# A change to a kernel

A Trainium2 kernel in raw Bass. Each change is traced through the code before it is run; then its result is given, and at the end why.

## The inputs

From the reference program:

~~~python
D_MODEL = 2048
BATCH = 1
SEQ = 512
DEPTH = 2
CHUNK = 64
N_MEM = 256
N_EVEN = (DEPTH + 1) // 2
N_ODD = DEPTH // 2
EPS = 1e-6
A_HEADS = 8
A_HEAD_DIM = 128
A_WIDTH = A_HEADS * A_HEAD_DIM
A_CONV = 4
B_HEADS = 8
B_QK_DIM = 64
B_QK_WIDTH = B_HEADS * 2 * B_QK_DIM
B_V_DIM = 2 * B_QK_DIM
B_WIDTH = B_HEADS * B_V_DIM
Q_BLOCK = 128
ROPE_THETA = 10000.0
C_WIDTH = D_MODEL
C_CONV = 3
M_HEADS = 4
M_HEAD_DIM = 128
M_WIDTH = M_HEADS * M_HEAD_DIM
AB_SIZES = (3 * A_WIDTH, A_WIDTH, A_HEADS, A_HEADS, B_QK_WIDTH, B_QK_WIDTH, B_WIDTH, B_WIDTH)
AB_IN = 4 * A_WIDTH + 2 * A_HEADS + 2 * B_QK_WIDTH + 2 * B_WIDTH
AB_OUT = A_WIDTH + B_WIDTH
kernel_name = 'hybrid_gdn_diffattn_shortconv_trunk'
_drawn_inputs = setup_inputs
def setup_inputs(seed: int = 0) -> dict:
    key = jax.random.key(seed)
    ks = jax.random.split(key, 22)
    f32 = jnp.float32
    def normal(k, shape, scale):
        return jax.random.normal(k, shape, f32) * scale
    def gain(k, shape):
        return 1.0 + normal(k, shape, 0.05)
    dt = jnp.exp(jax.random.uniform(ks[10], (N_EVEN, A_HEADS), f32, math.log(1e-3), math.log(1e-1)))
    return {
        'x': normal(ks[0], (BATCH, SEQ, D_MODEL), 1.0),
        'mem': normal(ks[1], (BATCH, N_MEM, D_MODEL), 1.0),
        'norm_pre': gain(ks[2], (DEPTH, D_MODEL)),
        'norm_post': gain(ks[3], (DEPTH, D_MODEL)),
        'xattn_norm_pre': gain(ks[4], (DEPTH, D_MODEL)),
        'xattn_norm_post': gain(ks[5], (DEPTH, D_MODEL)),
        'mem_norm': gain(ks[6], (DEPTH, D_MODEL)),
        'ab_w_in': normal(ks[7], (N_EVEN, D_MODEL, AB_IN), D_MODEL ** -0.5),
        'a_conv': normal(ks[8], (N_EVEN, A_CONV, 3 * A_WIDTH), A_CONV ** -0.5),
        'a_A_log': jnp.log(jax.random.uniform(ks[9], (N_EVEN, A_HEADS), f32, 1.0, 16.0)),
        'a_dt_bias': jnp.log(jnp.expm1(dt)),
        'a_out_norm': gain(ks[11], (N_EVEN, A_HEAD_DIM)),
        'b_lambda': normal(ks[12], (N_EVEN, 4, B_QK_DIM), 0.1),
        'b_out_norm': gain(ks[13], (N_EVEN, B_V_DIM)),
        'ab_w_out': normal(ks[14], (N_EVEN, AB_OUT, D_MODEL), AB_OUT ** -0.5),
        'c_w_in': normal(ks[15], (N_ODD, D_MODEL, 4 * C_WIDTH), D_MODEL ** -0.5),
        'c_conv': normal(ks[16], (N_ODD, C_CONV, C_WIDTH), C_CONV ** -0.5),
        'c_w_out': normal(ks[17], (N_ODD, C_WIDTH, D_MODEL), C_WIDTH ** -0.5),
        'm_w_q': normal(ks[18], (DEPTH, D_MODEL, 2 * M_WIDTH), D_MODEL ** -0.5),
        'm_w_kv': normal(ks[19], (DEPTH, D_MODEL, 2 * M_WIDTH), D_MODEL ** -0.5),
        'm_w_o': normal(ks[20], (DEPTH, M_WIDTH, D_MODEL), M_WIDTH ** -0.5),
    }
def setup_inputs(seed=0):
    import zlib
    import numpy as np
    out = dict(_drawn_inputs(seed))
    spreads = {}
    factors = {}
    for name, (base, spread) in spreads.items():
        noise = np.random.default_rng([zlib.crc32(name.encode()), seed]).standard_normal(out[name].shape)
        drawn = base * np.exp(spread * noise) if base else spread * noise
        out[name] = jnp.asarray(drawn.astype(out[name].dtype))
    for name, factor in factors.items():
        out[name] = (out[name] * factor).astype(out[name].dtype)
    return out
~~~

## The kernel

This version passes the check below. Parts that the changes do not touch are left out, as marked.

~~~python
import concourse.bass as bass
import concourse.mybir as mybir
import math
from contextlib import ExitStack
import numpy as np
F32, F32R = mybir.dt.float32, mybir.dt.float32r
ALU, ACT, AX = mybir.AluOpType, mybir.ActivationFunctionType, mybir.AxisListType
P = 128
T, D, MEM = 512, 2048, 256
KT = D // P
TT = T // P
EPS = 1e-6
HEADS, HD = 8, 128
QK = 64
MH = 4
CH = 64
LAM_INIT = 0.8 - 0.6 * math.exp(0.0)
AB_B = 4 * 1024 + 2 * HEADS
RAW_SLOTS, SPLIT_SLOTS = 4, 4
CW = 4 * 256
NEG = -1e30
BASE = 16
# ... lines 23 to 25 left out
C_KV, P_KV = C_AB + 16 * AB_ITERS, P_AB + 4 * AB_ITERS
C_OUT0, P_OUT0 = C_KV + 32, P_KV + 6
C_Q0, P_Q0 = C_OUT0 + 32, P_OUT0 + 8
# ... lines 29 to 35 stand in the diff
_at = 0
for _name, _width in (("ident", P), ("cumsum", P), ("suffix", P), ("half0", P), ("half1", P), ("causal", P),
# ... lines 38 to 52 left out
        self.sem, self.book, self.n, self.i = sem, book, 0, 0
    def round(self, i):
        self.n, self.i = 0, i
    def did(self, name=None):
        self.n += 1
        if name is not None:
            self.book[name] = self.n
        self.book["/"] = max(self.book.get("/", 0), self.n)
        return self.sem, 1
# ... lines 62 to 73 left out
    at_, total = [0.0], sum(weights.get(n, weights.get(n[0], 1.0)) for n in names[:-1])
# ... lines 75 to 78 left out
    at_ = [first]
# ... lines 80 to 106 left out
def opening_chunk(c):
    return (c % 2, 4 * (c // 2)) if c < 8 else (c // 4, 4 * (c % 4))
def kv_chunk(l, c):
    return (c // 4, 4 * (c % 4)) if c < 8 else (2 + c % 2, 4 * ((c - 8) // 2))
def opening_done(j):
# ... lines 112 to 125 stand in the diff
    return 12 * q + ("p1", "v5a", "v5", "C11", "C22a", "C22", "base_a", "base", "C12a", "C12", "C21a", "C21").index(name) + 1
def hops_at(names, slots, lo, hi):
    return [n for n, s in zip(names, slots) if lo <= s < hi]
def build(nc, books, dram):
    ctx = ExitStack()
    with ctx:
        sb = lambda name, width, dt=F32: ctx.enter_context(nc.sbuf_tensor(name, [P, width], dt))
        sem = lambda name: ctx.enter_context(nc.semaphore(name))
        steps = lambda name: Steps(sem(name), books.setdefault(name, {}))
        X = sb("residual", KT * T)
        X_at = nc.sbuf_base - 4 * KT * T
        H_both = sb("input_hi_lo", 2 * KT * T, F32R)
        H_hi, H_lo = H_both[:, 0:KT * T], H_both[:, KT * T:2 * KT * T]
        raw = sb("weights_raw", RAW_SLOTS * CW)
        w_hi = sb("weights_hi", SPLIT_SLOTS * CW, F32R)
        w_hi_at = nc.sbuf_base - 4 * SPLIT_SLOTS * CW
        w_lo = sb("weights_lo", SPLIT_SLOTS * CW, F32R)
# ... lines 143 to 151 left out
        work = sb("work", work_w)
        work_at = nc.sbuf_base - 4 * work_w
        turned_x = nc.alloc_sbuf_tensor_at("turned_first", [P, KT * T], F32R, offset=X_at)
        turned_y = nc.alloc_sbuf_tensor_at("turned_third", [P, KT * T // 2], F32R, offset=work_at)
        raw_a12 = nc.alloc_sbuf_tensor_at("weights_a12", [P, CW], F32, offset=w_hi_at + 4 * S_SLOTS * CW)
        raw_s3 = nc.alloc_sbuf_tensor_at("weights_s3", [P, CW], F32, offset=w_lo_at + 4 * S_SLOTS * CW)
        acc = [ctx.enter_context(nc.psum_tensor(f"acc{n}", [P, T], F32)) for n in range(4)]
        m01 = ctx.enter_context(nc.psum_tensor("m01", [P, 2, T], F32))
# ... lines 160 to 165 left out
        at = [0]
# ... lines 167 to 213 left out
        Y, acc_sq, cq, cz = wk(KT * T, 0), wk(T), wk(MH * T), wk(MH * T)
        assert wk.end <= kv_at
        sqt, rs_sq = cq[:, 0:2 * T], acc_sq
# ... lines 217 to 222 left out
        uu, cu, cv, bb = cq[:, 0:2 * T], cq[:, 2 * T:4 * T], cz[:, 0:2 * T], cz[:, 2 * T:4 * T]
        y_at = lambda n: Y[:, (KEPT_Y + 2 * (n % 4)) * T:(KEPT_Y + 2 * (n % 4) + 2) * T]
        y_tile = lambda k: Y[:, k * T:(k + 1) * T]
        dst = lambda j: (uu, cu, bb, bb)[j]
        corner_of = lambda j, f, h: dst(j)[:, f * T + h * HT:f * T + (h + 1) * HT]
        p1, v5, base = const[:, P:P + HT], t_v5[:, :], kept_base
# ... lines 229 to 243 stand in the diff
                both = H_both.rearrange("p (a k n) -> p a k n", a=2, n=T)[:, :, k, h * HT:(h + 1) * HT]
            return both, both[:, 0, :]
        s_bank = lambda q, pos: ((m01[:, 0, :], m01[:, 1, :], m23[:, 0, :]),
                                 (m23[:, 1, :], acc[2], acc[3]))[q % 2][S_BANK[pos]][:, 0:T]
        high_half, low_half = (lambda t: t[:, 0:HT]), (lambda t: t[:, HT:T])
        bank = lambda pair, n, width=T: acc[2 * (pair % 2) + n][:, 0:width]
# ... lines 250 to 258 left out
        xt = lambda k: X[:, bass.ds(k * T, T)]
        yt = lambda k: Y[:, bass.ds(k * T, T)]
# ... lines 261 to 268 left out
        hi_ready, lo_ready, chunk_used = sem("hi_ready"), sem("lo_ready"), sem("chunk_used")
        acc_free = sem("acc_free")
        blocks_out, blocks_in, inverse_out, inverse_in = (sem(n) for n in ("blocks_out", "blocks_in", "inverse_out", "inverse_in"))
        const_set = sem("const_set")
        decay_out, decay_in = sem("decay_out"), sem("decay_in")
        s_in = {(r, n): sem(f"wino_{r}_{n}_in") for r in ("r0", "r1", "r2") for n in range(2)}
        a22_in, s3_in = sem("wino_a22_in"), sem("wino_s3_in")
        s_sum = {name: sem(f"wino_{name}_summed") for name in ("S1", "S2", "S3", "S4")}
# ... lines 277 to 283 stand in the diff
        GM, GA, GV, GG = steps("delta_mm"), steps("delta_act"), steps("delta_vec"), steps("delta_pool")
        BM, BA, BV, BG = steps("attn_mm"), steps("attn_act"), steps("attn_vec"), steps("attn_pool")
        MM, MA, MV, MG = steps("mem_mm"), steps("mem_act"), steps("mem_vec"), steps("mem_pool")
        OA, OG = steps("outproj_act"), steps("outproj_pool")
        ZA, ZV = steps("split_act"), steps("split_vec")
        NM, NA, NV, NG = steps("norm_mm"), steps("norm_act"), steps("norm_vec"), steps("norm_pool")
# ... lines 290 to 292 left out
        WA, WV = steps("wino_act"), steps("wino_vec")
        YA, YV = steps("last_in_act"), steps("last_in_vec")
        FM, FA, FV, FG = steps("final_mm"), steps("final_act"), steps("final_vec"), steps("final_pool")
        block = ctx.enter_context(nc.Block())
        LAYERS_Q, LAYERS_O, P_Q, P_O = (C_Q0, C_Q1), (C_O0, C_O1), (P_Q0, P_Q1), (P_O0, P_O1)
        @block.sync
        def _(sp):
            sp.dma_start(par[:, :], dram["parameters"]).then_inc(params_in, 16)
            def load(w, block, g, n=0):
                if isinstance(n, int):
                    g, n = g + 16 * n, 0
                if g >= RAW_SLOTS:
                    sp.wait_ge(lo_ready, 16 * n + g - RAW_SLOTS + 1)
                c = g % RAW_SLOTS
                sp.dma_start(raw[:, c * CW:(c + 1) * CW], w[bass.ds(P * block, P), :]).then_inc(raw_in[c], 16)
# ... lines 308 to 367 left out
            for l in range(2):
                for c in range(16):
                    j, kt0 = kv_chunk(l, c)
                    load(dram["m_w_kv"], 16 * l + 4 * j + kt0 // 4, C_KV + 16 * l + c)
            for n in range(8):
                load_pair(dram["ab_w_out"], 4 * n, C_OUT0 + 4 * n)
                if n == 0:
                    for k in range(KT):
# ... lines 376 to 382 stand in the diff
                    load(dram["m_w_o"], 8 * l + n, LAYERS_O[l] + n)
            cross_loads(0)
            conv_sections = (0, 2, 1, 3)
            for c in range(16):
                j, kt0 = opening_chunk(c)
                load(dram["c_w_in"], 32 * conv_sections[j] + kt0 // 4, C_C + c)
                if c in (9, 11):
                    for k in range(8 * (c // 11), 8 * (c // 11) + 8):
# ... lines 391 to 430 stand in the diff
                if q % 4 == 2 and n < 4:
# ... lines 432 to 455 stand in the diff
                    .then_inc(gain_in, 16)
            cross_loads(1)
            for t in range(TT):
                for f in range(4):
                    sp.wait_ge(*(FG("z33") if (f, t) == (3, 3) else FV(f"z{f}{t}")))
                    sp.dma_start(dram["out"][t * P:(t + 1) * P, f * T:(f + 1) * T], token_y(f, t)).then_inc(out_done, 16)
            sp.wait_ge(out_done, 16 * 4 * TT)
        @block.scalar
        def _(act):
            is_split = set()
            def split(g, n=0):
                if isinstance(n, int):
                    g, n = g + 16 * n, 0
                    if g >= CHUNKS or g in is_split:
                        return
                    is_split.add(g)
                c, s = g % RAW_SLOTS, g % SPLIT_SLOTS
                act.wait_ge(raw_in[c], 16 * (g // RAW_SLOTS + 1) + 16 * (16 // RAW_SLOTS) * n)
                if g >= SPLIT_SLOTS:
                    act.wait_ge(chunk_used, 16 * n + g - SPLIT_SLOTS + 1)
                act.activation(w_hi[:, s * CW:(s + 1) * CW], raw[:, c * CW:(c + 1) * CW], ACT.Copy)\
                    .then_inc(hi_ready, 1)
# ... lines 478 to 737 left out
            def out_phase(r, c0, p0, per):
                OA.round(r)
                for n in range(8):
                    for c in range(per):
                        split(c0 + per * n + c + 1)
                        if c == 0 and n:
                            out_square(r, n - 1, p0 + n - 1)
                for c in (1, 2):
                    split(c0 + 8 * per + c)
                out_square(r, 7, p0 + 7)
# ... lines 748 to 799 left out
            def s_split(i):
                q, name = i // 7, S_ORDER[i % 7]
                if name == "A22":
                    act.wait_ge(a22_in, 16 * (q + 1))
                elif name in ("A11", "A12"):
# ... lines 805 to 812 stand in the diff
                act.activation(w_hi[:, s * CW:(s + 1) * CW], s_source(q, name), ACT.Copy).then_inc(s_hi, 1)
            def turned_high(b, n):
                if n == 0:
                    act.wait_ge(turn_in, 4 * b + 2)
                    to, of = four(turned_x, 4 * b, 0), before_first(b)
                elif n == 1:
                    act.wait_ge(turn_in, 4 * b + 4)
# ... lines 820 to 828 left out
            def scaled(kt):
                act.wait_ge(x_kept, 16 * KT)
                act.wait_ge(*NV("lo15", 1))
                for k in (kt, kt + 8):
                    act.activation(xt(k), xt(k), ACT.Copy, scale=pcol("norm_pre", KT + k)).then_inc(turn_scaled, 1)
# ... lines 834 to 836 left out
            def conv_first():
# ... lines 838 to 849 left out
                act.wait_ge(chunk_used, C_C + 16)
                act.wait_ge(acc_free, 2 * (P_C + 3))
                act.wait_ge(*VV("used2", 0))
# ... lines 853 to 885 stand in the diff
                        turned_high(s - 1, 3)
                    if s == 2:
                        z_tanh(n - 1)
                    if s == 17:
                        act.wait_ge(*WV("scaled", r))
# ... lines 891 to 899 left out
            def last_input(first, end):
                for k in OUT1_ORDER[first:end]:
# ... lines 902 to 904 left out
                    else:
                        act.wait_ge(s_used, S_CHUNKS)
                        act.wait_ge(y_back[k], 16)
                    act.activation(H_hi[:, k * T:(k + 1) * T], y_tile(k), ACT.Copy).then_inc(*YA.did(f"hi{k}"))
# ... lines 909 to 911 left out
            split(C_OUT1 + 2)
            z_tanh(7)
# ... lines 914 to 920 stand in the diff
                for u, (f, t) in enumerate(LAST_UNITS):
# ... lines 922 to 938 left out
        def _(pe):
# ... lines 940 to 1208 left out
            def ss_part(part, first, final):
                for t in range(TT):
                    last = pe.matmul(M[0][:, t:t + 1], part[:, t * P:(t + 1) * P], ones, start=first and t == 0,
                                     stop=final, skip_group_check=True)
                return last
# ... lines 1214 to 1233 left out
            def two_chunks(g, pair, ready):
                for half in range(2):
                    for n in range(2):
# ... lines 1237 to 1240 left out
                        for kt in (2 * half, 2 * half + 1):
                            pe.wait_ge(*ready(kt))
                            x = slice(kt * T, (kt + 1) * T)
                            for j in range(2):
                                o = s * CW + kt * 256 + j * P
                                pe.matmul(bank(pair + n, j), w_hi[:, o:o + P], H_hi[:, x], start=kt == 0, stop=False)
                                pe.matmul(bank(pair + n, j), w_hi[:, o:o + P], H_lo[:, x], start=False, stop=False)
                                last = pe.matmul(bank(pair + n, j), w_lo[:, o:o + P], H_hi[:, x], start=False, stop=kt == 3)
                        if half == 1:
# ... lines 1250 to 1256 stand in the diff
                    for c in range(per):
                        if n == 7 and c == per - 1:
                            last_chunk(c0 + per * n + c, p0 + n, 4 * c, 4 * per - 1, r)
                        else:
                            chunk(c0 + per * n + c, p0 + n, at[c], 4 * per - 1, ready=ready if n == 0 else None, first_kt=at[0])
            def norm(r):
                pe.wait_ge(*OA("s14", r))
# ... lines 1264 to 1392 left out
            conv_group(0, first=True)
            def wino_product(q, pos):
# ... lines 1395 to 1429 stand in the diff
        @block.vector
        def _(dve):
            TTO, STT, TS = dve.tensor_tensor, dve.scalar_tensor_tensor, dve.tensor_scalar
            is_split = set()
            def split(g, n=0):
                if isinstance(n, int):
                    g, n = g + 16 * n, 0
                    if g >= CHUNKS or g in is_split:
                        return
                    is_split.add(g)
                c, s = g % RAW_SLOTS, g % SPLIT_SLOTS
                dve.wait_ge(hi_ready, 16 * n + g + 1)
                TTO(w_lo[:, s * CW:(s + 1) * CW], raw[:, c * CW:(c + 1) * CW],
                    w_hi[:, s * CW:(s + 1) * CW].bitcast(F32), ALU.subtract).then_inc(lo_ready, 1)
# ... lines 1444 to 1833 left out
            def out_phase(r, c0, p0, per):
                def take(n):
                    if n < 7:
                        dve.wait_ge(chunk_used, done_at(p0 + n))
                    for j in range(2):
                        if n == 7:
                            dve.wait_ge(*(OA("s15", r) if j else NM("last0", r)))
                        dve.tensor_copy(yt(2 * n + j), bank(p0 + n, j)).then_inc(acc_free, 1)
                for n in range(8):
                    for c in range(per):
                        split(c0 + per * n + c + 1)
                        if c == 0 and n:
                            take(n - 1)
                for c in (1, 2):
                    split(c0 + 8 * per + c)
                take(7)
            def norm(r):
# ... lines 1851 to 1862 left out
                def scaled(k):
                    STT(out=yt(k), in0=yt(k), scalar=pcol(post, layer * KT + k), in1=M[1], op0=ALU.mult, op1=ALU.mult)\
                        .then_inc(*NV.did(f"y{k}"))
                def whole(k):
                    dve.wait_ge(*NV(f"y{k}", r))
                    TTO(xt(k), xt(k), yt(k), ALU.add).then_inc(*NV.did(f"x{k}"))
# ... lines 1869 to 1872 left out
                def low(k):
                    dve.wait_ge(*(NA(f"hi{k}", r) if k > 1 else NV.last()))
# ... lines 1875 to 1884 stand in the diff
                whole(1)
# ... lines 1886 to 2056 left out
            def s_split(i):
                q, name, s = i // 7, S_ORDER[i % 7], s_slot(i)
                dve.wait_ge(s_hi, i + 1)
                TTO(w_lo[:, s * CW:(s + 1) * CW], s_source(q, name), w_hi[:, s * CW:(s + 1) * CW].bitcast(F32), ALU.subtract)\
                    .then_inc(s_lo, 1)
            def weight_sum(q, name):
                r0, r1, r2 = (s_raw[r][q % 2] for r in ("r0", "r1", "r2"))
                if name == "S2":
                    dve.wait_ge(s_sum["S1"], 16 * (q + 1))
                    TTO(r0, r0, r2, ALU.add).then_inc(s_sum["S2"], 1)
                else:
                    dve.wait_ge(s_sum["S2"], q + 1)
                    TTO(r1, r1, r0, ALU.add).then_inc(s_sum["S4"], 1)
# ... lines 2070 to 2088 left out
            def conv_first():
# ... lines 2090 to 2112 left out
                for i in range(S_SLOTS):
                    s_split(i)
# ... lines 2115 to 2123 stand in the diff
                if pos == 0:
                    dve.wait_ge(s_p1, q + 1)
                    TTO(p1, low, p1, ALU.add).then_inc(s_ev, 1)
                elif pos == 2:
                    dve.wait_ge(s_ev, evacs(q, "p1"))
                    TTO(v5, high, p1, ALU.add).then_inc(s_ev, 1)
                    dve.wait_ge(s_ev, evacs(q, "v5a"))
# ... lines 2131 to 2219 left out
            split(C_OUT1 + 2)
            finish(7, 3)
# ... lines 2222 to 2229 stand in the diff
        @block.gpsimd
        def _(pool):
# ... lines 2232 to 2270 left out
                    power(stat, powed, 4).then_inc(*BG.did(f"pow{h}"))
            pool.wait_ge(*GM("fb", 3))
# ... lines 2273 to 2280 stand in the diff
                pool.wait_ge(s3_in, 16 * (q + 1))
                pool.dma_start(s_s3(q), quarter(0), accum_op=ALU.add).then_inc(s_sum["S3"], 16)
                pool.wait_ge(s_in["r2", q % 2], 16 * (q // 2 + 1))
                pool.dma_start(s_raw["r2"][q % 2], quarter(3), accum_op=ALU.add).then_inc(s_sum["S1"], 16)
            for r in range(3):
# ... lines 2286 to 2289 left out
                elif r == 2:
                    pool.wait_ge(*WV("cb", 6))
                else:
# ... lines 2293 to 2301 stand in the diff
                for k in range(KT):
# ... lines 2303 to 2308 stand in the diff
                if r == 1:
                    for q in range(S_PAIRS):
# ... lines 2311 to 2313 left out
                pool.tensor_tensor(powed[:, t:t + 1], stat[:, t:t + 1], minus_half[:, 0:1], ALU.pow).then_inc(*FG.did(f"pow{t}"))
            pool.wait_ge(*FA("y33"))
# ... lines 2316 to 2322 stand in the diff
            return c0 + per * (pair - p0 + 1)
def shape_constants():
# ... lines 2325 to 2344 left out
def kernel(x, mem, norm_pre, norm_post, xattn_norm_pre, xattn_norm_post, mem_norm, ab_w_in, a_conv, a_A_log,
# ... lines 2346 to 2354 left out
    by_block = lambda w: w.reshape(-1, 4, P, w.shape[1] // 256, 256).transpose(3, 0, 2, 1, 4).reshape(-1, CW)
    def by_quarter(w):
# ... lines 2357 to 2362 stand in the diff
              "parameters": np.ascontiguousarray(parameters), "lambda": np.ascontiguousarray(everywhere(b_lambda)),
# ... lines 2364 to 2370 stand in the diff
        nc = bacc.Bacc("TRN2", target_bir_lowering=False, num_devices=1, dynamic_dma_scratch_size=1024)
        dram = {n: nc.dram_tensor("in_" + n, a.shape, F32, kind="ExternalInput").ap() for n, a in arrays.items()}
        dram["out"] = nc.dram_tensor("out", (T, D), F32, kind="ExternalOutput").ap()
        dram["blocks"] = nc.dram_tensor("diagonal_blocks", (64, BASE * BASE), F32, kind="Internal").ap()
        dram["decays"] = nc.dram_tensor("decay_rows", (4 * HEADS, P), F32, kind="Internal").ap()
        dram["x_kept"] = nc.dram_tensor("residual_kept", (KT, P, T), F32, kind="Internal").ap()
        dram["y_kept"] = nc.dram_tensor("conv_kept", (KEPT_Y, P, T), F32, kind="Internal").ap()
        dram["inverses"] = nc.dram_tensor("block_inverses", (BASE, 64 * BASE), F32, kind="Internal").ap()
# ... lines 2379 to 2381 left out
~~~

## The check

Each version is built for the chip and then run in the instruction-level simulator with its race detector on. The run must end, and the outputs must be finite and agree with the reference within bounds. A version can fail by a data race, a semaphore race, a deadlock, NaN or inf, wrong values, a read of memory that it has not written, or a refusal by the build. The simulator fills memory that was never written with NaN and refuses most reads of bytes that still belong to an earlier tile. The race detector takes semaphore waits and drains, with what follows from them, as order. Queue order serves between TensorE's matmuls and transposes, except in the row-tile case below; on another engine it does not order a compute instruction's write after an earlier compute instruction's read, whatever the distance. It also counts as data races, when nothing orders them, two engines on one PSUM bank and 32-partition quadrant, reads included; two matmuls from different row tiles of one tiling mode into one bank and quadrant; and two Pool instructions in which different Q7 cores both read or both write the same 16 partitions, the cores being counted from each operand's start partition. A wait on an engine's compute instruction covers its earlier compute instructions. Most reads of SBUF or PSUM bytes last written under another tensor's name are refused, padding included.

## Change 1, to the kernel above

~~~diff
--- before.py
+++ after.py
@@ -29,7 +29,7 @@
 C_O0, P_O0 = C_Q0 + 16, P_Q0 + 4
 C_C, P_C = C_O0 + 8, P_O0 + 8
 C_OUT1, P_OUT1 = C_C + 16, P_C + 4
-C_Q1, P_Q1 = C_OUT1 + 32, P_OUT1 + 8
+C_Q1, P_Q1 = C_OUT1 + 8, P_OUT1 + 2
 C_O1, P_O1 = C_Q1 + 16, P_Q1 + 4
 CHUNKS = C_O1 + 8
 CONST = {}
@@ -112,14 +112,17 @@
     return 7 + j if j < 2 else 4 * (j + 1)
 S_ORDER = ("A11", "S3", "S1", "A12", "S2", "S4", "A22")
 S_BANK, S_FRESH = (0, 1, 2, 0, 1, 2, 1), (0, 1, 2, 5)
-S_PAIRS = 28
+S_PAIRS, OUT_PAIRS = 28, 6
 S_CHUNKS = 7 * S_PAIRS
+S_ALL = 7 * (S_PAIRS + OUT_PAIRS)
 S_SLOTS = 3
 HT = T // 2
 OUT1_TILES = (8, 0, 4, 12)
 OUT1_ORDER = (8, 9, 10, 11, 0, 1, 2, 3, 4, 5, 6, 7, 12, 13, 14, 15)
 KEPT_Y = 8
 SUMS_AT, HIGHS_AT, LOWS_AT = {9: 0, 13: 1}, {10: 0, 13: 1}, {11: 0, 14: 1}
+def run_of(q):
+    return (0, S_PAIRS, C_C) if q < S_PAIRS else (S_PAIRS, S_PAIRS + OUT_PAIRS, C_OUT1 - 8)
 def s_slot(i):
     return (i + 2) % S_SLOTS
 def evacs(q, name):
@@ -229,15 +232,22 @@
         v7 = const[:, P + HT:P + HT + T]
         s_raw = {"r0": (raw[:, 0:CW], raw[:, CW:2 * CW]), "r2": (raw[:, 2 * CW:3 * CW], raw[:, 3 * CW:4 * CW]),
                  "r1": (mv[:, 0:CW], raw_a12[:, :]), "r3": (mk[:, 0:CW], mk[:, 0:CW])}
-        s_s3 = lambda q: raw[:, CW:2 * CW] if q == 0 else raw_s3[:, :]
+        s_s3 = lambda q: raw[:, CW:2 * CW] if q in (0, S_PAIRS) else raw_s3[:, :]
         home = {"A11": "r0", "S2": "r0", "S1": "r2", "A12": "r1", "S4": "r1", "A22": "r3"}
         s_source = lambda q, name: s_s3(q) if name == "S3" else s_raw[home[name]][q % 2]
         four = lambda t, k, h: t.rearrange("p (k n) -> p k n", n=T)[:, k:k + 4, h * HT:(h + 1) * HT]
         fourths = lambda b: Y[:, 10 * T + 4 * b * HT:10 * T + 4 * (b + 1) * HT].rearrange("p (k n) -> p k n", n=HT)
+        turned_o = nc.alloc_sbuf_tensor_at("turned_third_out", [P, KT * T // 2], F32R, offset=work_at + 4 * (KT + 1) * T)
+        third_out = work[:, (KT + 1) * T:(KT + 9) * T]
+        fourths_out = lambda b: Y[:, 4 * T:6 * T].rearrange("p (k n) -> p k n", n=HT) if b else four(Y, 8, 0)
+        sq_out = lambda k: (Y[:, (14 + k % 2) * T:(15 + k % 2) * T] if k < 12 else cq[:, (k % 2) * T:(k % 2 + 1) * T])
+        out_corner = lambda n, f, h: Y[:, (2 * n + f) * T + h * HT:(2 * n + f) * T + (h + 1) * HT]
+        corner = lambda q, f, h: corner_of(q % 4, f, h) if q < S_PAIRS else out_corner(q - S_PAIRS + 2, f, h)
         before_first, before_second, before_third = (lambda b, k=k, t=t: four(t, 4 * b + k, 1) for k, t in ((0, X), (8, X), (0, Y)))
-        def moving(pos, kt):
+        def moving(q, pos, kt):
             if pos in (1, 2, 4):
-                tile_, k = ((turned_y, kt), (turned_x, kt), (turned_x, kt + 8))[(1, 2, 4).index(pos)]
+                third = turned_y if q < S_PAIRS else turned_o
+                tile_, k = ((third, kt), (turned_x, kt), (turned_x, kt + 8))[(1, 2, 4).index(pos)]
                 both = tile_[:, k * T:(k + 1) * T].rearrange("p (a n) -> p a n", a=2)
             else:
                 k, h = ((kt, 0), (kt + 8, 0), (kt + 8, 1), (kt, 1))[(0, 3, 5, 6).index(pos)]
@@ -277,7 +287,7 @@
         s_hi, s_lo, s_used = (sem(f"wino_{n}") for n in ("hi", "lo", "used"))
         s_p1, s_p7, s_c11, s_ev = (sem(f"wino_{n}") for n in ("p1", "p7", "c11", "evacuated"))
         turn_scaled, turn_in, turn_hi, turn_lo = (sem(f"turned_{n}") for n in ("scaled", "sums", "hi", "lo"))
-        x_kept, y_kept, x_back = sem("x_kept"), sem("y_kept"), sem("x_back")
+        x_kept, y_kept, x_back, x_back2 = (sem(n) for n in ("x_kept", "y_kept", "x_back", "x_back2"))
         y_back = [sem(f"y_back{k}") for k in range(KEPT_Y)]
         SM, SA, SV, SG = steps("start_mm"), steps("start_act"), steps("start_vec"), steps("start_pool")
         EA, EV = steps("evac_act"), steps("evac_vec")
@@ -376,7 +386,7 @@
                         sp.wait_ge(*ZV(f"lo{k}"))
                         sp.dma_start(xt(k), dram["x"][k]).then_inc(reloaded, 16)
             def cross_loads(l):
-                for c in range(16):
+                for c in range(4 * l, 16):
                     j, kt0 = opening_chunk(c)
                     load(dram["m_w_q"], 16 * l + 4 * j + kt0 // 4, LAYERS_Q[l] + c)
                 for n in range(8):
@@ -391,40 +401,49 @@
                         sp.wait_ge(*(NG(f"x{k}", 1) if k > 1 else NV(f"x{k}", 1)))
                         sp.dma_start(dram["x_kept"][k], xt(k)).then_inc(x_kept, 16)
             def s_load(q, at, home_, sem_):
-                block = 4 * (8 * conv_sections[q % 4] + q // 4 + 1) + at
-                sp.dma_start(home_, dram["c_w_in"][P * block:P * (block + 1), :]).then_inc(sem_, 16)
+                if q < S_PAIRS:
+                    w, block = dram["c_w_in"], 4 * (8 * conv_sections[q % 4] + q // 4 + 1) + at
+                else:
+                    w, block = dram["c_w_out"], 4 * (q - S_PAIRS + 2) + at
+                sp.dma_start(home_, w[P * block:P * (block + 1), :]).then_inc(sem_, 16)
             def s_loads(q):
-                if q == 0:
-                    sp.wait_ge(lo_ready, C_C + 14)
+                first, _, base = run_of(q)
+                new = q - first
+                if new == 0:
+                    sp.wait_ge(lo_ready, base + 14)
                     s_load(q, 2, s_s3(q), s3_in)
-                if q < 2:
-                    sp.wait_ge(lo_ready, C_C + 15 + q)
+                if new < 2:
+                    sp.wait_ge(lo_ready, base + 15 + new)
                 else:
                     sp.wait_ge(s_lo, 7 * (q - 2) + 3)
                     sp.wait_ge(s_sum["S2"], q - 1)
                 s_load(q, 2, s_raw["r2"][q % 2], s_in["r2", q % 2])
-                if q == 0:
-                    sp.wait_ge(lo_ready, C_C + 13)
-                elif q == 1:
-                    sp.wait_ge(s_lo, 2)
+                if new == 0:
+                    sp.wait_ge(lo_ready, base + 13)
+                elif new == 1:
+                    sp.wait_ge(s_lo, 7 * first + 2)
                 else:
                     sp.wait_ge(s_lo, 7 * (q - 2) + 5)
                     sp.wait_ge(s_sum["S4"], q - 1)
                 s_load(q, 0, s_raw["r0"][q % 2], s_in["r0", q % 2])
                 if q == 0:
                     sp.wait_ge(*CM("o3", 0))
-                elif q == 1:
-                    sp.wait_ge(chunk_used, C_C + 16)
+                elif new == 1:
+                    sp.wait_ge(chunk_used, base + 16)
                     s_load(q, 2, s_s3(q), s3_in)
-                else:
+                elif new > 1:
                     sp.wait_ge(s_lo, 7 * (q - 2) + 6)
                 s_load(q, 1, s_raw["r1"][q % 2], s_in["r1", q % 2])
-                if q > 1:
+                if new > 1:
                     sp.wait_ge(s_lo, 7 * (q - 1) + 2)
                     s_load(q, 2, s_s3(q), s3_in)
                 if q:
                     sp.wait_ge(s_lo, 7 * q)
                 s_load(q, 3, s_raw["r3"][0], a22_in)
+            def after_pairs(end, c):
+                q = end - 2 + c % 2
+                sp.wait_ge(s_lo, 7 * q + (5 if c < 2 else 3))
+                sp.wait_ge(s_sum["S4" if c < 2 else "S2"], q + 1)
             for q in range(S_PAIRS):
                 s_loads(q)
                 n = q // 4
@@ -432,24 +451,31 @@
                     sp.wait_ge(*WV("y", n))
                     sp.dma_start(dram["y_kept"][2 * n:2 * n + 2].rearrange("k p n -> p k n"),
                                  y_at(n).rearrange("p (k n) -> p k n", k=2)).then_inc(y_kept, 16)
-            for n in range(8):
+            for n in range(2):
                 for c in (0, 2, 1, 3) if n == 0 else range(4):
                     if n == 0:
-                        q = S_PAIRS - 2 + c % 2
-                        sp.wait_ge(s_lo, 7 * q + (5 if c < 2 else 3))
-                        sp.wait_ge(s_sum["S4" if c < 2 else "S2"], q + 1)
+                        after_pairs(S_PAIRS, c)
                     load(dram["c_w_out"], 4 * n + OUT1_TILES[c] // 4, C_OUT1 + 4 * n + c)
                     if (n, c) == (0, 2):
                         sp.wait_ge(s_used, 7 * (S_PAIRS - 1) + 2)
                         sp.wait_ge(y_kept, 16 * 4)
                         for k in range(KEPT_Y):
                             sp.dma_start(y_tile(k), dram["y_kept"][k]).then_inc(y_back[k], 16)
-                if n == 0:
-                    sp.wait_ge(s_used, 7 * (S_PAIRS - 1) + 5)
+            for q in range(S_PAIRS, S_PAIRS + OUT_PAIRS):
+                s_loads(q)
+            for c in (0, 2, 1, 3):
+                j, kt0 = opening_chunk(c)
+                after_pairs(S_PAIRS + OUT_PAIRS, c)
+                load(dram["m_w_q"], 16 + 4 * j + kt0 // 4, C_Q1 + c)
+                if c == 2:
                     sp.wait_ge(x_kept, 16 * KT)
-                    for k in range(KT):
+                    sp.wait_ge(s_used, S_ALL - 7 + 3)
+                    for k in range(8):
                         sp.dma_start(xt(k), dram["x_kept"][k]).then_inc(x_back, 16)
-            sp.wait_ge(s_lo, S_CHUNKS)
+            sp.wait_ge(s_used, S_ALL - 7 + 5)
+            for k in range(8, KT):
+                sp.dma_start(xt(k), dram["x_kept"][k]).then_inc(x_back2, 16)
+            sp.wait_ge(s_lo, S_ALL)
             sp.wait_ge(*CM("o3", 0))
             for n, home in enumerate((mk, mv)):
                 sp.dma_start(home[:, 0:2 * T], dram["gain_row"][:, 2 * n * T:2 * (n + 1) * T].broadcast_to([P, 2 * T]))\
@@ -805,8 +831,9 @@
                     act.wait_ge(s_in[home[name], q % 2], 16 * (q // 2 + 1))
                 else:
                     act.wait_ge(s_sum[name], 16 * (q + 1) if name in ("S1", "S3") else q + 1)
-                if i < S_SLOTS:
-                    act.wait_ge(chunk_used, C_C + 13 + s_slot(i))
+                first, _, base_ = run_of(q)
+                if i < 7 * first + S_SLOTS:
+                    act.wait_ge(chunk_used, base_ + 13 + s_slot(i))
                 else:
                     act.wait_ge(s_used, i - S_SLOTS + 1)
                 s = s_slot(i)
@@ -853,33 +880,35 @@
                 for k in range(2):
                     act.activation(bb[:, k * T:(k + 1) * T], bank(P_C + 3, k), ACT.Copy).then_inc(acc_free, 1)
             conv_first()
+            def product_copy(i, ready):
+                q, pos = divmod(i, 7)
+                if pos == 1:
+                    act.wait_ge(s_used, i)
+                    if q:
+                        act.wait_ge(s_ev, evacs(q - 1, "C21"))
+                    act.activation(p1, high_half(s_bank(q, 0)), ACT.Copy).then_inc(s_p1, 1)
+                elif pos == 2:
+                    act.wait_ge(s_used, i)
+                    if q:
+                        act.wait_ge(s_ev, evacs(q - 1, "base"))
+                    act.activation(v7, s_bank(q, 1), ACT.Copy).then_inc(s_p7, 1)
+                elif pos == 4:
+                    act.wait_ge(s_used, i)
+                    for sem_, at_ in ready:
+                        act.wait_ge(sem_, at_)
+                    act.activation(corner(q, 0, 0), high_half(s_bank(q, 3)), ACT.Copy).then_inc(s_c11, 1)
             def wino_group(n):
                 r = n - 1
                 WA.round(r)
                 for s in range(28):
-                    i, q = 28 * r + s, 4 * r + s // 7
-                    j = s // 7
-                    if s % 7 == 1:
-                        act.wait_ge(s_used, i)
-                        if q:
-                            act.wait_ge(s_ev, evacs(q - 1, "C21"))
-                        act.activation(p1, high_half(s_bank(q, 0)), ACT.Copy).then_inc(s_p1, 1)
-                    if s % 7 == 2:
-                        act.wait_ge(s_used, i)
-                        if q:
-                            act.wait_ge(s_ev, evacs(q - 1, "base"))
-                        act.activation(v7, s_bank(q, 1), ACT.Copy).then_inc(s_p7, 1)
-                    if s % 7 == 4:
-                        act.wait_ge(s_used, i)
-                        if j == 3:
-                            act.wait_ge(*WV("cb", r))
-                        elif j == 2:
-                            act.wait_ge(*WV("y", r))
-                        elif r:
-                            act.wait_ge(*WV("cu" if j == 0 else "conv", r - 1))
-                        else:
-                            act.wait_ge(acc_free, 2 * (P_C + 4))
-                        act.activation(corner_of(j, 0, 0), high_half(s_bank(q, 3)), ACT.Copy).then_inc(s_c11, 1)
+                    i, j = 28 * r + s, s // 7
+                    if j == 3:
+                        ready = [WV("cb", r)]
+                    elif j == 2:
+                        ready = [WV("y", r)]
+                    else:
+                        ready = [WV("cu" if j == 0 else "conv", r - 1) if r else (acc_free, 2 * (P_C + 4))]
+                    product_copy(i, ready)
                     if i and i + 2 < S_CHUNKS:
                         s_split(i + 2)
                     if n == 1 and s in (1, 2):
@@ -914,7 +943,62 @@
             last_input(8, 12)
             split(C_OUT1 + 3)
             last_input(12, 16)
-            out_phase(2, C_OUT1, P_OUT1, 4)
+            def turned_high_out(b, n):
+                if n == 0:
+                    act.wait_ge(turn_in, 8 + 4 * b + 2)
+                    to, of = four(turned_x, 4 * b, 0), before_first(b)
+                elif n == 1:
+                    act.wait_ge(turn_in, 8 + 4 * b + 3)
+                    to, of = four(turned_x, 4 * b + 8, 0), before_second(b)
+                elif n == 2:
+                    act.wait_ge(turn_in, 8 + 4 * b + 1)
+                    to, of = four(turned_o, 4 * b, 0), four(third_out, 4 * b, 1)
+                else:
+                    act.wait_ge(turn_in, 16)
+                    act.wait_ge(chunk_used, C_OUT1 + 8)
+                    to, of = four(H_hi, 4 * b, 1), fourths_out(b)
+                act.activation(to, of, ACT.Copy, scale=-1.0 if n == 1 else 1.0).then_inc(turn_hi, 1)
+            def out_squares(k, ready):
+                act.wait_ge(*ready)
+                if k > 1:
+                    act.wait_ge(*OG(f"a{k - 2}", 2))
+                act.activation(sq_out(k), yt(k), ACT.Square).then_inc(*OA.did(f"s{k}"))
+            def wino_out():
+                OA.round(2)
+                split(C_OUT1 + 4)
+                for n in (2, 0, 1):
+                    turned_high_out(0, n)
+                split(C_OUT1 + 5)
+                for k in (0, 1):
+                    out_squares(k, (acc_free, 2 * P_OUT1 + k + 1))
+                split(C_OUT1 + 6)
+                for n in (2, 0, 1):
+                    turned_high_out(1, n)
+                split(C_OUT1 + 7)
+                for i in range(S_CHUNKS, S_CHUNKS + S_SLOTS):
+                    s_split(i)
+                for i in range(S_CHUNKS, S_ALL):
+                    q, pos = divmod(i, 7)
+                    n = q - S_PAIRS + 2
+                    product_copy(i, [(turn_lo, 16)] + ([OG("a11", 2)] if n == 7 else []))
+                    if i > S_CHUNKS and i + 2 < S_ALL:
+                        s_split(i + 2)
+                    if n == 2 and pos in (1, 2):
+                        turned_high_out(pos - 1, 3)
+                    if pos in (2, 3):
+                        k = 2 * n - 4 + pos
+                        if n == 7 and pos == 2:
+                            act.wait_ge(s_used, S_ALL - 7 + 2)
+                        out_squares(k, (acc_free, 2 * (P_OUT1 + 2)) if n == 2 else (s_ev, evacs(q - 1, "C21")))
+                    if i >= S_ALL - 2:
+                        act.wait_ge(s_used, i)
+                        split(C_Q1 + i - S_ALL + 2)
+                q = S_PAIRS + OUT_PAIRS - 1
+                out_squares(14, (s_ev, evacs(q, "C12")))
+                out_squares(15, (s_ev, evacs(q, "C21")))
+                act.wait_ge(s_used, S_ALL)
+                split(C_Q1 + 2)
+            wino_out()
             norm(2)
             cross(1)
             def last_projection():
@@ -1250,7 +1334,7 @@
                             last.then_inc(chunk_used, 1)
             def out_phase(r, c0, p0, per, ready):
                 NM.round(r)
-                at = OUT1_TILES if r == 2 else (0, 4, 8, 12)
+                at = (0, 4, 8, 12)
                 if per == 1:
                     two_chunks(c0, p0, ready)
                 for n in range(0 if per > 1 else 2, 8):
@@ -1395,35 +1479,46 @@
                 i = 7 * q + pos
                 s, out = s_slot(i), s_bank(q, pos)
                 pe.wait_ge(s_hi, i + 1)
+                first = run_of(q)[0]
                 if pos in (0, 1, 2):
                     if q == 0:
                         pe.wait_ge(*SV("rs_sq"))
-                    elif q == 1:
-                        pe.wait_ge(acc_free, 2 * (P_C + 4))
-                    else:
+                    elif q - first == 1:
+                        pe.wait_ge(acc_free, 2 * (P_C + 4) if q == 1 else 2 * (P_OUT1 + 2))
+                    if q > 1:
                         pe.wait_ge(s_ev, evacs(q - 2, ("C11", "C21", "C12")[pos]))
                 elif pos == 4:
                     pe.wait_ge(s_p7, q + 1)
                 else:
                     pe.wait_ge(s_ev, evacs(q, {3: "p1", 5: "v5", 6: "C22"}[pos]))
                 for kt in range(8):
-                    if q == 0 and pos in (1, 2, 4):
-                        pe.wait_ge(turn_lo, 3 * (kt // 4) + (1, 2, 4).index(pos) + 1)
-                    elif q == 0 and pos == 6:
-                        pe.wait_ge(turn_lo, 6 + kt // 4 + 1)
+                    turned = 8 * (q // S_PAIRS)
+                    if q == first and pos in (1, 2, 4):
+                        pe.wait_ge(turn_lo, turned + 3 * (kt // 4) + (1, 2, 4).index(pos) + 1)
+                    elif q == first and pos == 6:
+                        pe.wait_ge(turn_lo, turned + 6 + kt // 4 + 1)
                     o = s * CW + kt * P
-                    pe.matmul(out.rearrange("p (a n) -> p a n", a=2), w_hi[:, o:o + P], moving(pos, kt)[0],
+                    pe.matmul(out.rearrange("p (a n) -> p a n", a=2), w_hi[:, o:o + P], moving(q, pos, kt)[0],
                               start=kt == 0 and pos in S_FRESH, stop=False, skip_group_check=True)
                 pe.wait_ge(s_lo, i + 1)
                 for kt in range(8):
                     o = s * CW + kt * P
-                    last = pe.matmul(high_half(out), w_lo[:, o:o + P], moving(pos, kt)[1], start=False, stop=kt == 7,
+                    last = pe.matmul(high_half(out), w_lo[:, o:o + P], moving(q, pos, kt)[1], start=False, stop=kt == 7,
                                      skip_group_check=True)
                 last.then_inc(s_used, 1)
             for q in range(S_PAIRS):
                 for pos in range(7):
                     wino_product(q, pos)
-            out_phase(2, C_OUT1, P_OUT1, 4, lambda kt: YV(f"lo{kt}"))
+            NM.round(2)
+            for n in range(2):
+                for c in range(4):
+                    chunk(C_OUT1 + 4 * n + c, P_OUT1 + n, OUT1_TILES[c], KT - 1,
+                          ready=(lambda kt: YV(f"lo{kt}")) if n == 0 else None, first_kt=OUT1_TILES[0])
+            for q in range(S_PAIRS, S_PAIRS + OUT_PAIRS):
+                for pos in range(7):
+                    wino_product(q, pos)
+            pe.wait_ge(*OG("a13", 2))
+            ss_part(acc_sq, True, False).then_inc(*NM.did("last0"))
             norm(2)
             cross(1, 2)
             last_projection()
@@ -1875,10 +1970,10 @@
                     STT(out=H_lo[:, k * T:(k + 1) * T], in0=xt(k), scalar=pcol(pre, next_layer * KT + k),
                         in1=H_hi[:, k * T:(k + 1) * T].bitcast(F32), op0=ALU.mult, op1=ALU.subtract)\
                         .then_inc(*NV.did(f"lo{k}"))
-                dve.wait_ge(acc_free, 2 * (P_OUT0 + 8, P_O0 + 8, P_OUT1 + 8, P_O1 + 8)[r])
+                dve.wait_ge(acc_free, 2 * (P_OUT0 + 8, P_O0 + 8, P_OUT1 + 2, P_O1 + 8)[r])
+                scaled(0)
                 if r == 2:
-                    dve.wait_ge(x_back, 16 * KT)
-                scaled(0)
+                    dve.wait_ge(x_back, 16 * 8)
                 whole(0)
                 scaled(1)
                 scaled(2)
@@ -2115,9 +2210,9 @@
                 dve.wait_ge(*VV.last())
             conv_first()
             def evacuate_product(q, pos):
-                j, out = q % 4, s_bank(q, pos)
+                out = s_bank(q, pos)
                 high, low = high_half(out), low_half(out)
-                c01, c10, c11, c00 = (corner_of(j, f, h) for f, h in ((0, 1), (1, 0), (1, 1), (0, 0)))
+                c01, c10, c11, c00 = (corner(q, f, h) for f, h in ((0, 1), (1, 0), (1, 1), (0, 0)))
                 if pos == 1:
                     return
                 dve.wait_ge(s_used, 7 * q + pos + 1)
@@ -2222,8 +2317,62 @@
             finish(7, 4)
             last_input(8, 12)
             split(C_OUT1 + 3)
+            split(C_OUT1 + 4)
             last_input(12, 16)
-            out_phase(2, C_OUT1, P_OUT1, 4)
+            def turned_sums_out(b):
+                (low0, low1), (high0, high1) = ([four(Y, 4 * b + k, h) for h in range(2)] for k in (0, 8))
+                dve.wait_ge(s_used, S_CHUNKS)
+                for k in range(4 * b, 4 * b + 4):
+                    dve.wait_ge(y_back[k], 16)
+                TTO(four(third_out, 4 * b, 1), high1, low1, ALU.subtract).then_inc(turn_in, 1)
+                TTO(before_first(b), low0, low1, ALU.subtract).then_inc(turn_in, 1)
+                dve.wait_ge(turn_in, 8 + 4 * b + 2)
+                TTO(before_second(b), high1, before_first(b), ALU.add).then_inc(turn_in, 1)
+                dve.wait_ge(turn_in, 8 + 4 * b + 3)
+                TTO(fourths_out(b), before_second(b), high0, ALU.subtract).then_inc(turn_in, 1)
+            def turned_low_out(b):
+                for n in (2, 0, 1):
+                    of = four(third_out, 4 * b, 1) if n == 2 else (before_first, before_second)[n](b)
+                    home_, k = (turned_o if n == 2 else turned_x), 4 * b + (0, 8, 0)[n]
+                    dve.wait_ge(turn_hi, 8 + 3 * b + (2, 0, 1).index(n) + 1)
+                    if n == 1:
+                        dve.wait_ge(turn_in, 8 + 4 * b + 4)
+                    STT(out=four(home_, k, 1), in0=of, scalar=-1.0 if n == 1 else 1.0,
+                        in1=four(home_, k, 0).bitcast(F32), op0=ALU.mult, op1=ALU.subtract).then_inc(turn_lo, 1)
+            def fourth_low_out(b):
+                dve.wait_ge(turn_hi, 14 + b + 1)
+                TTO(four(H_lo, 4 * b, 1), fourths_out(b), four(H_hi, 4 * b, 1).bitcast(F32), ALU.subtract).then_inc(turn_lo, 1)
+            def take_out(n):
+                dve.wait_ge(chunk_used, done_at(P_OUT1 + n))
+                for j in range(2):
+                    dve.tensor_copy(yt(2 * n + j), bank(P_OUT1 + n, j)).then_inc(acc_free, 1)
+            def wino_out():
+                turned_sums_out(0)
+                split(C_OUT1 + 5)
+                take_out(0)
+                turned_sums_out(1)
+                split(C_OUT1 + 6)
+                turned_low_out(0)
+                split(C_OUT1 + 7)
+                turned_low_out(1)
+                for i in range(S_CHUNKS, S_CHUNKS + S_SLOTS):
+                    s_split(i)
+                take_out(1)
+                for i in range(S_CHUNKS, S_ALL):
+                    if i > S_CHUNKS:
+                        evacuate_product((i - 1) // 7, (i - 1) % 7)
+                        if i + 2 < S_ALL:
+                            s_split(i + 2)
+                    q, pos = divmod(i, 7)
+                    if pos in (0, 2):
+                        weight_sum(q, ("S2", "S4")[pos // 2])
+                    if q == S_PAIRS and pos in (1, 2):
+                        fourth_low_out(pos - 1)
+                    if i >= S_ALL - 2:
+                        split(C_Q1 + i - S_ALL + 2)
+                evacuate_product(S_PAIRS + OUT_PAIRS - 1, 6)
+                split(C_Q1 + 2)
+            wino_out()
             norm(2)
             cross(1, 2)
             last_projection()
@@ -2273,8 +2422,9 @@
             for i in range(4):
                 attention_pair(i)
             def wino_sums(q):
-                block = 4 * (8 * (0, 2, 1, 3)[q % 4] + q // 4 + 1)
-                quarter = lambda at_: dram["c_w_in"][P * (block + at_):P * (block + at_ + 1), :]
+                w, block = ((dram["c_w_in"], 4 * (8 * (0, 2, 1, 3)[q % 4] + q // 4 + 1)) if q < S_PAIRS else
+                            (dram["c_w_out"], 4 * (q - S_PAIRS + 2)))
+                quarter = lambda at_: w[P * (block + at_):P * (block + at_ + 1), :]
                 if q:
                     pool.wait_ge(s_sum["S3"], 16 * q)
                     pool.wait_ge(s_sum["S1"], 16 * q)
@@ -2293,9 +2443,11 @@
                     pool.wait_ge(*NM("ss2", r - 1))
                 pool.memset(acc_sq, 0.0).then_inc(*OG.did())
                 for k in range(KT - 2):
+                    if r == 2 and k >= 2 and k % 2 == 0 and k // 2 <= OUT_PAIRS:
+                        wino_sums(S_PAIRS + k // 2 - 1)
                     pool.wait_ge(*OA(f"s{k}", r))
                     pool.wait_ge(*OG.last())
-                    pool.tensor_tensor(acc_sq, acc_sq, sqt[:, (k % 2) * T:(k % 2 + 1) * T], ALU.add)\
+                    pool.tensor_tensor(acc_sq, acc_sq, sq_out(k) if r == 2 else sqt[:, (k % 2) * T:(k % 2 + 1) * T], ALU.add)\
                         .then_inc(*OG.did(f"a{k}"))
                 pool.wait_ge(*NV("stat", r))
                 power(stat, powed, 4).then_inc(*NG.did("pow"))
@@ -2303,6 +2455,8 @@
                     if k < 2:
                         continue
                     pool.wait_ge(*NV(f"y{k}", r))
+                    if r == 2 and k in (2, 8):
+                        pool.wait_ge(*((x_back, 16 * 8) if k == 2 else (x_back2, 16 * 8)))
                     pool.tensor_tensor(xt(k), xt(k), yt(k), ALU.add).then_inc(*NG.did(f"x{k}"))
                 pool.wait_ge(*NV("stat2", r))
                 power(stat, powed, 4).then_inc(*NG.did("pow2"))
@@ -2316,7 +2470,7 @@
             y4 = token_y(3, 3).rearrange("p (k n) -> p k n", n=P)
             pool.tensor_tensor(y4, y4, token_x(3, 3), ALU.add).then_inc(*FG.did("z33"))
 def done_at(pair):
-    for p0, c0, n, per in ((P_O1, C_O1, 8, 1), (P_Q1, C_Q1, 4, 4), (P_OUT1, C_OUT1, 8, 4), (P_C, C_C, 32, 4),
+    for p0, c0, n, per in ((P_O1, C_O1, 8, 1), (P_Q1, C_Q1, 4, 4), (P_OUT1, C_OUT1, 2, 4), (P_C, C_C, 32, 4),
                            (P_O0, C_O0, 8, 1), (P_OUT0, C_OUT0, 12, 4), (P_KV + 5, C_KV + 24, 1, 8), (P_KV + 3, C_KV + 16, 2, 4),
                            (P_KV + 2, C_KV + 8, 1, 8), (P_AB, C_AB, 34, 4)):
         if not isinstance(pair, int) or pair >= p0:
@@ -2357,6 +2511,9 @@
         own = w.reshape(2, 8, P, w.shape[1] // 256, 2, P).transpose(3, 4, 0, 2, 1, 5).reshape(-1, CW)
         whole = by_block(w).reshape(4, 8, -1)
         return np.concatenate([whole[:, 0:1], own.reshape(4, 8, -1)[:, 1:]], axis=1).reshape(-1, CW)
+    def halves_of_pairs(w):
+        own = w.reshape(2, 8, P, w.shape[1] // 256, 2, P).transpose(3, 4, 0, 2, 1, 5).reshape(8, -1)
+        return np.concatenate([by_block(w).reshape(8, -1)[:2], own[2:]]).reshape(-1, CW)
     both_layers = lambda w: np.concatenate([by_block(w[0]), by_block(w[1])])
     ab = np.asarray(ab_w_in)[0]
     arrays = {"x": np.ascontiguousarray(np.asarray(x)[0].T).reshape(KT, P, T), "mem": np.ascontiguousarray(np.asarray(mem)[0].T).reshape(KT, P, MEM), "constants": shape_constants(),
@@ -2364,7 +2521,7 @@
               "ab_w_in": np.concatenate([by_block(ab[:, :AB_B - 2 * HEADS]), by_block(ab[:, AB_B:])]),
               "gate_w": np.ascontiguousarray(ab[:, AB_B - 2 * HEADS:AB_B].reshape(KT, P, 2 * HEADS).transpose(1, 0, 2).reshape(P, -1)),
               "ab_w_out": by_block(np.asarray(ab_w_out)[0]), "c_w_in": by_quarter(np.asarray(c_w_in)[0]),
-              "c_w_out": by_block(np.asarray(c_w_out)[0]), "m_w_q": both_layers(np.asarray(m_w_q)),
+              "c_w_out": halves_of_pairs(np.asarray(c_w_out)[0]), "m_w_q": both_layers(np.asarray(m_w_q)),
               "m_w_kv": both_layers(np.asarray(m_w_kv)), "m_w_o": both_layers(np.asarray(m_w_o)), "gain_row": np.asarray(xattn_norm_post)[1].reshape(1, D)}
     books = {}
     for final in (False, True):
~~~

### Trace

1. The hunks, in order.
 - Constants: `C_Q1 = C_OUT1 + 8`, `P_Q1 = P_OUT1 + 2`, `OUT_PAIRS = 6`, `S_ALL = 7 * 34 = 238`, and `run_of`.
 - Buffers: `turned_o` and `third_out` lie at tiles KT+1 to KT+8 of `work`. New are `fourths_out`, `sq_out`, `out_corner` and `corner`; `s_s3` and `moving` change.
 - Semaphores: `x_back2` is added.
 - Sync: `cross_loads` starts at chunk 4*l; `s_loads` serves pairs 28 to 33; X is reloaded in two halves.
 - ScalarE: the `s_split` base, `product_copy`, and a new `wino_out` with squares and turned highs.
 - TensorE: `out_phase(2)` becomes two chunk groups, six pairs and an `ss_part`.
 - VectorE: the norm waits, `corner`, and a new `wino_out` (sums, lows, `take_out`).
 - Pool: `wino_sums` between the square additions, and the `x_back` waits.
 - Host: `done_at` takes 2 pairs, and `halves_of_pairs` reorders `c_w_out`.

2. Layout of `work`. `Y, acc_sq, cq, cz = wk(KT * T, 0), wk(T), wk(MH * T), wk(MH * T)` puts Y at tiles 0-15, `acc_sq` at 16, `cq` at 17-20 and `cz` at 21-24. `third_out` is tiles 17-24, so it is `cq` plus `cz`, and `turned_o` (KT*T/2 = 8T) has the same bytes. Nothing goes out of bounds. VectorE writes half 1 under the name `work`, ScalarE reads it and writes half 0 under `turned_o`, and VectorE then overwrites half 1 under `turned_o` by `in0=of`. Each read is thus of a name that wrote last. The readers of `cq` and `cz` from the seventh conv group are partly in omitted lines.

3. Turn counters. The first run ends with `turn_in` 8, `turn_hi` 8 and `turn_lo` 8. In the second, for b=0: third brings `turn_in` to 9, first to 10, second to 11, fourth to 12. ScalarE waits 9 for n=2, 10 for n=0 and 11 for n=1: correct. `turn_hi` is 9-11 for b=0, 12-14 for b=1, and 15-16 for the fourths, matching `14 + b + 1`. TensorE waits 8+1, 8+2, 8+3 for positions 1, 2, 4 at kt 0-3 and 8+4, 8+5, 8+6 at kt 4-7, in the order of `for n in (2, 0, 1)`, then 15 and 16 for position 6. These counts agree.

4. X bytes. Does `before_first` overwrite `turned_x` while TensorE reads it? `dve.wait_ge(s_used, S_CHUNKS)` comes first, so the reads of pair 27 are over. At the end, position 2 reads `turned_x` tiles 0-7, and `wait_ge(s_used, S_ALL - 7 + 3)` is its completion; position 4 reads tiles 8-15 and the second half waits `+ 5`. Both close. `x_back` reaches 128 and `x_back2` 128, as the norm and Pool waits ask.

5. Y tiles 0-3. `turned_sums_out(0)` reads low tiles 0-3 and high tiles 8-11. `take_out(0)` then writes tiles 0 and 1 on the same engine. Is the earlier read ordered? `dve.wait_ge(turn_in, 8 + 4 * b + 3)`, i.e. 11, covers third, first and second, which are all the readers of the low tiles in that function. The suspicion closes there.

6. Y tiles 14-15. `sq_out = lambda k: (Y[:, (14 + k % 2) * T:...] if k < 12 ...`, so the square of k=0 writes tile 14 and that of k=1 writes tile 15, full width. Who still needs those tiles? In `turned_sums_out(b)` the operands are `four(Y, 4 * b + k, h)` for k in (0, 8); for b=1 the high ones are tiles 12, 13, 14, 15, both halves. `TTO(four(third_out, 4 * b, 1), high1, low1, ...)`, `TTO(before_second(b), high1, ...)` and `TTO(fourths_out(b), before_second(b), high0, ...)` read them.

7. The order between the two engines. VectorE runs `turned_sums_out(0)`, `split(C_OUT1 + 5)`, `take_out(0)`, `turned_sums_out(1)`. ScalarE runs `split(C_OUT1 + 4)`, the three turned highs of b=0, `split(C_OUT1 + 5)`, and `out_squares(k, (acc_free, 2 * P_OUT1 + k + 1))` for k=0 and 1, and only after that `split(C_OUT1 + 6)` and the highs of b=1.
 The square of k=0 therefore waits for `acc_free` 2*P_OUT1+1, which the first copy of `take_out(0)` gives; k=1 waits for the second copy. Both copies stand before `turned_sums_out(1)` in VectorE's stream.

8. Could another wait on ScalarE cover the sums of b=1? The turned highs of b=0 wait `turn_in` 9, 10 and 11, all from b=0; the sums of b=1 give 13 to 16. `split(C_OUT1 + 5)` waits only for its raw load and `chunk_used`, which come from sync and TensorE; TensorE's chunks take H, not the sums. For k=0 and 1 `if k > 1` skips the `OG` wait. Is the `acc_free` count perhaps later than it looks? `P_OUT1 = P_C + 4` and the product phase uses `acc_free, 2 * (P_C + 4)` as the total already reached; the pairs' `take_out(0)` and `take_out(1)` bring it to 2*(P_OUT1+2), the figure TensorE and the norm wait for. So 2*P_OUT1+1 is indeed the first copy. Nothing orders the square's write of tile 14 after the reads of b=1.

9. In effect the release of the square is immediately followed by the reads on the other engine, so overlap is likely, and if a square lands first the sums use y0 squared in place of the conv output. The write is on ScalarE, the read on VectorE, the bytes are the same. The Trainium skill's architecture page describes the engines as parallel processors that synchronize only through semaphores.

10. Remaining places. Fourths of b=1 in Y tiles 4-5: the first corner copy waits `(turn_lo, 16)`, so both readers are done. Tiles 14-15 as the corner of n=7 wait `OG("a11", 2)`: Pool has finished reading those squares. Squares 12 and 13 in `cq` wait `s_used, S_ALL - 7 + 2`, the last reading of `turned_o`.
 Pool: `wino_sums(28)` stands before k=2, after squares 0 and 1, which need no product of the new run; `wino_sums(29)` follows a3, whose square is issued at pair 28 position 3, before the split of pair 29 position 1 at pair 28 position 6. For pair 33, a11 comes from pair 32 position 3. No cycle appears here. H tiles 0-7, half 1, are overwritten after `chunk_used, C_OUT1 + 8`, and position 5 reads tiles 8-15 only.
 Weights: blocks 0-1 of `c_w_out` stay in the old order, and pairs 28-33 address `4 * (q - S_PAIRS + 2)`, columns 2-7, as `halves_of_pairs` lays them out.

11. Weighing. The counts, the reload of X and the sharing of `cq` close. What remains is the square of outputs 0 and 1 written into Y tiles 14 and 15 while `turned_sums_out(1)` still reads them, with no wait on any path between. This holds on every schedule as a missing order, whichever engine arrives first, and it comes before any later use of wrong sums. The forecast is that the race detector reports ScalarE's square against VectorE's reads in the second-half sums.

Verdict before the run: it fails with a data race (chance of passing: 5 in 100).

### Result

The version failed with a data race.

~~~text
RaceCondition: Single-core race (core 0)
WRITE(work) without proper synchronization with prior op READ(work) which is DVE instruction #1951, but this WRITE is only synchronized with DVE instructions through #1949.
Prior Instruction I-20357 : DVE TensorTensor wait:S[y_back7]>=16 out=[dt.float32@work_set+11008:[[17024, 128], [512, 4], [1, 256]]] in=[dt.float32@work_set+6400:[[17024, 128], [512, 4], [1, 256]], dt.float32@work_set+2304:[[17024, 128], [512, 4], [1, 256]]] op=AluOpType.subtract  update:S[turned_sums]++1
Current Instruction I-3976 : ACT Activation wait:S[acc_free]>=125 out=[dt.float32@work_set+7168:[[17024, 128], [1, 512]]] in=[dt.float32@work_set:[[17024, 128], [1, 512]], 0, 1, 0] func=ActivationFunctionType.Square  update:S[outproj_act]++1
~~~

## Trying a fix

Steps 6 to 8 found it: the ACT write at 7168 is tile 14, square 0, released by `acc_free` 125; DVE #1951 is the third-sum subtraction of `turned_sums_out(1)`, reading tiles 12 to 15. The repair must hold squares 0 and 1 until `turn_in` 16.

~~~diff
--- before.py
+++ after.py
@@ -971,5 +971,5 @@
                 split(C_OUT1 + 5)
                 for k in (0, 1):
-                    out_squares(k, (acc_free, 2 * P_OUT1 + k + 1))
+                    out_squares(k, (turn_in, 16))
                 split(C_OUT1 + 6)
                 for n in (2, 0, 1):
~~~

`turn_in` 16 is the last sum of b=1, so it covers every read of tiles 14 and 15 and, earlier in the same queue, both copies of `take_out(0)`. Those sums need no later ScalarE work and nothing from Pool's additions, so no cycle appears. The risk is a second fault behind the first, in the six pairs, the reload of X or left-out code that the stopped run never reached; the printed counts there agree. Chance of passing: 72 in 100.

The patched version passed the check.

The pass confirms the missing order between squares 0 and 1 and the b=1 sums, and brings out no second fault. The message names square 0 alone; that square 1 lacked the order too is read from the code, and the patch holds both; the patched version was not run on a chip. The patch cures the fault, since increment 16 is the last sum reading those tiles. The missing order between these squares and those sums was the fault itself. The patch also holds ScalarE's following `split(C_OUT1 + 6)` and the b=1 turned highs until 16, as they stand behind the squares in its queue. With the squares and their wait moved behind those highs, neither would be held by it; the wait for 16 would still be needed, since the highs wait only for 13 to 15.

## Why change 1 failed

The deciding rule is the check's: semaphore waits and drains, with what follows from them, order two engines. The Trainium skill's architecture page agrees, as step 9 says. Before the change the squares went into `sqt`, part of `cq`, as Pool's replaced addition shows, so a square overwrote no Y tile and had no reader of a Y tile to wait for. The body of `out_square`, with its waits, is left out. A chip may compute the sums from squares; not run.

The trace in hindsight. The forecast was right. Steps 6 to 8 decided it, and the message bears them out.

Step 5 is false in "third, first and second, which are all the readers of the low tiles": second is `TTO(before_second(b), high1, before_first(b), ALU.add)` and reads no low tile; the readers are third and first, and the wait for 11 covers both.

Step 2 left the earlier readers of `cq` and `cz` to omitted lines; the patched version's pass settles that in the simulator only. In step 9 "immediately" fits square 1 only: after the release of square 0 the second copy of `take_out(0)` still stands before the sums.

To carry over. When a write is moved into a buffer that other instructions must still read, check that semaphore waits or drains, or what follows from them, order it after every one of those reads, and not merely after the producer of the value it is computed from.
